# A change to a kernel

A Trainium2 kernel in raw Bass. Each change is traced through the code before it is run; then its result is given, and at the end why.

## The inputs

From the reference program:

~~~python
D_MODEL = 1024
BATCH = 1
SEQ = 1024
DEPTH = 1
DEC_BATCH = 8
DEC_SEQ = 8
PAST_LEN = 8192
PAGE_SIZE = 128
N_BRANCH = 4
W_BR = D_MODEL // 2
POOL_WINDOWS = (2, 4, 8, 16)
N_POOL_GROUPS = 4
POOL_GW = W_BR // N_POOL_GROUPS
POOL_PREV = max(POOL_WINDOWS) - 1
SCONV_K = 3
CCONV_K = 31
CHUNK = 128
N_SGU_GROUPS = 4
SGU_GW = W_BR // N_SGU_GROUPS
N_MEM = 256
N_XHEADS = 4
XHEAD_DIM = D_MODEL // N_XHEADS
D_FF = 4 * D_MODEL
EPS = 1e-6
SPLIT_POINTS = (W_BR, 2 * W_BR, 3 * W_BR, 4 * W_BR, 6 * W_BR, 8 * W_BR)
PROJ_W = 8 * W_BR + N_BRANCH * D_MODEL
kernel_name = 'gated_parallel_pool_conv_sgu_conformer_decoder_step'
~~~

The reference program's inputs, by name, type and shape:

~~~text
x_prompt: float32 [1, 1024, 1024]
x_sample: float32 [8, 8, 1024]
state_pool: float32 [1, 8, 15, 512]
state_sconv: float32 [1, 8, 2, 512]
state_cconv: float32 [1, 8, 30, 512]
cache_mem_k: float32 [1, 8, 256, 4, 256]
cache_mem_v: float32 [1, 8, 256, 4, 256]
mem_prompt: float32 [1, 256, 1024]
norm_mix_g: float32 [1, 1024]
w_in: float32 [1, 1024, 8192]
pool_w: float32 [1, 4, 128, 128]
pool_scale: float32 [1, 512]
sconv_w: float32 [1, 3, 512]
sgu_ln_g: float32 [1, 512]
sgu_ln_b: float32 [1, 512]
sgu_w: float32 [1, 4, 128, 128]
sgu_b: float32 [1, 4, 128]
cconv_w: float32 [1, 31, 512]
cconv_b: float32 [1, 512]
cconv_ln_g: float32 [1, 512]
cconv_ln_b: float32 [1, 512]
w_branch: float32 [1, 4, 512, 1024]
b_gate: float32 [1, 4, 1024]
w_mix_out: float32 [1, 1024, 1024]
norm_x_g: float32 [1, 1024]
norm_mem_g: float32 [1, 1024]
w_xq: float32 [1, 1024, 1024]
w_xk: float32 [1, 1024, 1024]
w_xv: float32 [1, 1024, 1024]
w_xo: float32 [1, 1024, 1024]
norm_ffn_g: float32 [1, 1024]
w_ff1: float32 [1, 1024, 4096]
w_ff2: float32 [1, 4096, 1024]
norm_f_g: float32 [1024]
~~~

## The kernel

This version passes the check below. Parts that the changes do not touch are left out, as marked.

~~~python
import itertools
from contextlib import ExitStack
import concourse.bass as bass
from concourse import mybir
F32 = mybir.dt.float32
F32R = mybir.dt.float32r
ALU = mybir.AluOpType
ACT = mybir.ActivationFunctionType
AX_X = mybir.AxisListType.X
P = 128
D_MODEL = 1024
SEQ = 1024
DEC_B, DEC_L = 8, 8
N_SAMPLE = DEC_B * DEC_L
T = SEQ + N_SAMPLE
W_BR = 512
KT = D_MODEL // P
# ... lines 18 to 75 left out
HT = T // 2
HC = HT // 2
HALVES = [slice(0, HT), slice(HT, T)]
PAIRS = KT // 2
# ... lines 80 to 88 left out
BLOCK2 = {1: "A11", 2: "A12", 7: "A11", 5: "A21", 6: "A11", 4: "A22", 3: "A12"}
# ... lines 90 to 103 left out
def raws_in(block, u):
    return 16 * u + (16 * (S_FF // 2) if block in ("A11", "A21") else 16 * (UG + 2))
def blocks_in(block, c, q):
    return raws_in(block, U1 + PAIRS * c + q)
def done(u, p):
    return 7 * UG + 7 * u + K_OF[p] + 1
def slot_free(u, p):
    return done(u - 1, p)
# ... lines 112 to 115 left out
def slot_given(x):
    return half_done(x - 5) if x >= 5 else done(U1 - 1, RING2[x])
def held_free(h):
    return product_done((h - 5) // 2) if h >= 5 else done(U1 - 1, HELD2[h])
# ... lines 120 to 155 left out
        at = divmod(n, 7) if n < 7 * U1 else n - 7 * U1
# ... lines 157 to 163 left out
ATTEND = {4 * G + 5 + 2 * dt + mt: (G, dt, (mt,)) for G in range(7) for dt in range(2) for mt in range(2)}
ATTEND.update({33 + dt: (7, dt, (0, 1)) for dt in range(2)})
ATTENDED = {u: (G, dt) for u, (G, dt, mts) in ATTEND.items() if mts[-1] == 1}
K_BANKS = [6, 7, 4, 5]
S_ORDER = [0, 4, 1, 5, 2, 6, 3, 7]
C_ROWS = 4
MADE = [(5, 0), (6, 0), (5, 1), (6, 1), (5, 2), (6, 2), (5, 3), (6, 3), (7, 0), (7, 1), (7, 2), (7, 3), (4, 0), (4, 3)]
MADE_POOL = [(4, 1), (4, 2)]
HI_OF = MADE[:8] + MADE_POOL + MADE[8:]
LO_OF = ([(6, 1), (6, 2), (6, 0), (6, 3)] + [(5, j) for j in range(4)] + [(7, j) for j in range(4)]
         + [(4, j) for j in (1, 2, 0, 3)])
Z_LANES = 3
NORM_ACT = 7
TAPS_D = {3: 7, 4: 6, 5: 7, 6: 6, 7: 5, 12: 4, 14: 3, 16: 4, 18: 7}
TAPS_CU = [(1, 8), (1, 9), (1, 9), (1, 9)]
TAPS_A = [6, 6, 5, 3]
TAPS_B = [6, 8]
assert sum(TAPS_D.values()) + 2 + sum(sum(t) for t in TAPS_CU) + sum(TAPS_A + TAPS_B) == CT * CCONV_K
class Chain:
    def __init__(self, eng, sem):
        self.eng, self.sem, self.n = eng, sem, 0
    def link(self, ins):
        self.n += 1
        ins.then_inc(self.sem, 1)
        self.eng.wait_ge(self.sem, self.n)
def build(nc, a, o, scratch):
    ctx = ExitStack()
    with ctx:
        _build(nc, a, o, scratch, ctx)
def _build(nc, a, o, scratch, ctx):
    base = nc.sbuf_base + (-nc.sbuf_base) % 32
    def at(name, shape, offset, dt=F32):
        return nc.alloc_sbuf_tensor_at(name, shape, dt, offset=base + offset)
    def S(name):
        return ctx.enter_context(nc.semaphore(name))
    Q = [REGION * i for i in range(5)]
    R1 = Q[2]
    o_w = 5 * REGION
    o_t = o_w + 6 * 4096
    o_c = o_t + 3 * TILE
    w_raw = at("w_raw", [P, 2, 1024], o_w)
    w_hi = at("w_hi", [P, 2, 1024], o_w + 8192, F32R)
    w_lo = at("w_lo", [P, 2, 1024], o_w + 16384, F32R)
    tmp = [at(f"tmp{i}", [P, T], o_t + i * TILE) for i in range(3)]
    ident = at("ident", [P, P], o_c)
    vec_b = at("vec_b", [P, VB_N * 4], o_c + 512)
    ones = at("ones", [P, 1], o_c + 768)
    warm = at("warm", [P, 1], R1 + 26880)
    assert o_c + 800 <= nc.sbuf_usable_end - base
    h_hi = at("h_hi", [P, KT, T], Q[0], F32R)
    h_lo = at("h_lo", [P, KT, T], Q[1], F32R)
    x_res = at("x_res", [P, KT, T], Q[0])
    xs_hi = at("xs_hi", [P, KT, T], Q[1], F32R)
    xs_lo = at("xs_lo", [P, KT, T], Q[2], F32R)
    area = {p: Q[1] + i * 4 * 2 * HT * 4 for p, i in {1: 0, 6: 1, 5: 2, 2: 4, 7: 5, 3: 6, 4: 7}.items()}
    opnd = {p: at(f"opnd{p}", [P, PAIRS, 2, HT], area[p], F32R) for p in ORDER}
    o_s = Q[1] + 3 * 4 * 2 * HT * 4
    slot_at = {1: o_s, 6: o_s + 4096, 5: o_s + 8192, 2: o_s + 12288,
               7: o_w + 16384, 3: o_w + 12288, 4: o_w + 20480}
    slot = {p: at(f"slot{p}", [P, 2, PAIRS, P], slot_at[p], F32R) for p in ORDER}
    opnd_f = {p: at(f"opnd_f{p}", [P, PAIRS, 2, HT], area[p]) for p in ORDER}
# ... lines 225 to 234 stand in the diff
    s_tmp = at("s_tmp", [P, 2, PAIRS, P], o_w + 8192)
    x_late = at("x_late", [P, KT // 2, T], area[3])
    x_back = at("x_back", [P, T], Q[0] + 7 * HT * 4)
    v_col, eps_v2 = vec_b[:, 0:9], vec_b[:, 16:25]
    stage = [at(f"stage{i}", [P, 7, HT], Q[0] + i * (REGION - 7 * HT * 4)) for i in range(2)]
    s1, u2 = tmp[2][:, HALVES[0]], tmp[2][:, HALVES[1]]
    u3, u4 = tmp[1][:, HALVES[0]], tmp[1][:, HALVES[1]]
    merged = at("merged", [P, KT, T], Q[4])
    br_hi = [at(f"br_hi{i}", [P, CT, T], Q[3 - i], F32R) for i in range(2)]
    br_lo = [at(f"br_lo{i}", [P, CT, T], Q[3 - i] + CT * TILE, F32R) for i in range(2)]
    mv_hi = at("mv_hi", [P, KT, T], Q[3], F32R)
    mv_lo = at("mv_lo", [P, KT, T], Q[4], F32R)
    slots_d = at("slots_d", [P, 5, EXT_D], R1)
    xn = at("xn", [P, 2, 1024], R1)
    x_gain = at("x_gain", [P, 2, 1024], R1 + 8192)
    ws_raw = at("ws_raw", [P, HEADS, P], R1 + 16384)
    bd_raw = at("bd_raw", [N_SAMPLE, HEADS, N_SAMPLE], R1 + 18432)
    cc_raw = at("cc_raw", [120, 2, W_BR], R1 + 19456)
    pl_raw = at("pl_raw", [120, W_BR], R1 + 23552)
    oA = R1 + 27200
    xring = at("xring", [P, 4, 1024], oA)
    ext_a = at("ext_a", [P, 2, EXT_A], oA)
    sums = at("sums", [P, 2, EXT_A], oA + 9792)
    pooled = at("pooled", [P, T], oA + 19584)
    mem_hi = at("mem_hi", [P, KT, N_MEM], oA + 16384, F32R)
    mem_lo = at("mem_lo", [P, KT, N_MEM], oA + 24576, F32R)
    kv_out = at("kv_out", [P, MT, W_BR], oA + 12288)
    tail_d = at("tail_d", [N_SAMPLE, 2, W_BR], oA + 8192)
    tail_a = at("tail_a", [N_SAMPLE, 2, W_BR], oA + 23936)
    tail_b = at("tail_b", [N_SAMPLE, 2, W_BR], o_t)
    v_out = at("v_out", [N_SAMPLE, W_BR], oA)
    oV = R1 + 59968
    v_tok = at("v_tok", [P, 9, W_BR], oV)
    b_h = at("b_h", [P, T], Q[4])
    ext_b = at("ext_b", [P, EXT_B], Q[4] + TILE)
    oR = R1 + 78464
    vring = at("vring", [P, 2, T], oR)
    oring = at("oring", [P, 2, T], oR + 2 * TILE)
    prod = at("prod", [P, DEC_B, DEC_L, CCONV_K], oR + 2 * TILE)
    oK = oR + 4 * TILE
    ws_t = at("ws_t", [P, HEADS, P], oK)
    bd_t = at("bd_t", [N_SAMPLE, HEADS, N_SAMPLE], oK + 2048)
    st_pool = at("st_pool", [P, CT, 120], oK + 3072)
    st_sc = at("st_sc", [P, CT, 16], oK + 4992)
    vec_a = at("vec_a", [P, VA_N * 4], oK + 5248)
    pool_wt = at("pool_wt", [P, CT, P], oK + 5888)
    small = at("small", [P, 128], oK + 7936)
    assert oK + 8448 <= 5 * REGION
    sc_raw = at("sc_raw", [16, W_BR], o_t)
    vec_raw = at("vec_raw", [VA_N + VB_N, W_BR], o_t + 2048)
    ln_g = at("ln_g", [P, W_BR], o_t)
    ln_b = at("ln_b", [P, W_BR], o_t + 2048)
    bias_s = at("bias_s", [P, HEADS, P], o_t + TILE)
    tailbuf = at("tailbuf", [P, CT, CCONV_H + N_SAMPLE], o_t + TILE + 2048)
    g_area = {5: Q[3], 6: Q[3] + 4 * 2 * HT * 4, 7: Q[2], 4: Q[2] + 4 * 2 * HT * 4}
    g_opnd = {p: at(f"g_opnd{p}", [P, PAIRS, 2, HT], g_area[p], F32R) for p in g_area}
    g_opnd_f = {p: at(f"g_opnd_f{p}", [P, PAIRS, 2, HT], g_area[p]) for p in g_area}
    g_slot_at = {1: oR + TILE, 6: oK, 2: Q[4], 3: Q[4] + TILE, 5: o_w + 4096, 7: o_w + 12288, 4: o_w + 20480}
    g_slot = {p: at(f"g_slot{p}", [P, 2, PAIRS, P], g_slot_at[p], F32R) for p in g_slot_at}
    g_slot_f = {p: at(f"g_slot_f{p}", [P, 2, PAIRS, P], g_slot_at[p]) for p in g_slot_at}
    g_raw = {b: at(f"g_raw_{b}", [P, PAIRS, P], o_w + ofs)
             for b, ofs in (("A11", 0), ("A12", 2048), ("A21", 8192), ("A22", 10240))}
# ... lines 297 to 319 left out
    y_t = [at("y_t0", [P, 4, D_MODEL], area[1]), at("y_t1", [P, 4, D_MODEL], area[5])]
    y_s = at("y_s", [P, D_MODEL], area[7])
    gf = at("gf", [P, D_MODEL], area[7] + 4096)
    junk = at("junk", [P, 2, D_MODEL], area[7] + 8192)
    fst = at("fst", [P, 3, 9], area[7] + 16384)
# ... lines 325 to 340 left out
    def gate_quarter(u, which):
        return gate_rows(u, int(which[0]) - 1)[:, HALVES[int(which[1]) - 1]]
    def gate_source(p):
        if p in (1, 2, 4):
            return g_raw[{1: "A11", 2: "A12", 4: "A22"}[p]][:, :, :]
        return {5: g_slot_f[5][:, 1, :, :], 6: g_slot_f[6][:, 1, :, :], 7: g_tmp[:, 0, :, :], 3: g_tmp[:, 1, :, :]}[p]
    def gate_operand(p, j):
        if p in g_opnd:
            return g_opnd[p][:, j, 0, :], g_opnd[p][:, j, 1, :]
        kt, cols = {1: (2 * j, HALVES[0]), 2: (2 * j + 1, HALVES[0]), 3: (2 * j + 1, HALVES[1])}[p]
        return h_hi[:, kt, cols], h_lo[:, kt, cols]
    def h_quarters(j):
        views = {}
        for e in range(2):
            for h in range(2):
                views["hi", e, h] = h_hi[:, 2 * j + e, HALVES[h]].bitcast(F32)
                views["lo", e, h] = h_lo[:, 2 * j + e, HALVES[h]].bitcast(F32)
        return views
    def gate_raw_in(block, u):
        return 16 * (u + 1) + {"A11": SETUP, "A21": VECTORS}.get(block, 0)
# ... lines 361 to 369 left out
    def w_source(p, u=1):
        if u == 0 and p in (3, 7):
            return {3: sum0_3, 7: sum0_7}[p][:, :, :]
        if p in (1, 2, 4):
            return (raw1 if u else raw0)[{1: "A11", 2: "A12", 4: "A22"}[p]][:, :, :]
# ... lines 375 to 381 left out
    def quarter(q, which):
        return x_res[:, 2 * q + (which > 20), HALVES[which % 10 - 1]]
# ... lines 384 to 391 left out
    def late_source(p, j):
        if p in (2, 3):
            return xs_tile(2 * j + 1)[:, HALVES[p - 2]]
        return x_res[:, 2 * j, HALVES[1 if p == 7 else 0]]
# ... lines 396 to 489 left out
    raw_blocks_in = {b: S(f"raw_{b}") for b in ("A12", "A22")}
    g_raw_in = {"A11": setup_in, "A21": vec_in, **raw_blocks_in}
    w_op_hi, w_op_lo, products_done = S("w_op_hi"), S("w_op_lo"), S("half_products_done")
    g_w_hi, g_w_lo, g_done = w_op_hi, w_op_lo, products_done
# ... lines 494 to 498 left out
    scaled, xs_hi_done, xs_lo_done, res_sq, sumsq = (
        S("scaled"), S("xs_hi_done"), S("xs_lo_done"), S("res_sq"), S("sumsq"))
# ... lines 501 to 516 left out
    x_t, late_hi, late_lo = S("x_t"), S("late_hi"), S("late_lo")
# ... lines 518 to 520 left out
    raw_in = {"A11": w_in_dram[0], "A21": w_in_dram[1], **raw_blocks_in}
# ... lines 522 to 564 left out
    def _(sp):
# ... lines 566 to 625 left out
        def gate_weights(block, u):
            if u == 0:
                sp.wait_ge(w_begun, S_GATE)
            elif block == "A11":
                sp.wait_ge(g_w_lo, gate_done(u - 1, 1))
                sp.wait_ge(g_sums, 4 * (u - 1) + SUM_OF[7])
            elif block == "A12":
                sp.wait_ge(g_w_lo, gate_done(u - 1, 2))
                sp.wait_ge(g_sums, 4 * (u - 1) + SUM_OF[3])
            elif block == "A21":
# ... lines 636 to 639 left out
            e, m = int(block in ("A12", "A22")), IN_G + 2 * u + int(block in ("A21", "A22"))
# ... lines 641 to 682 left out
        for u in range(UG):
            for block in ("A11", "A12", "A21", "A22"):
# ... lines 685 to 749 left out
        def raw_load(block, u):
            if u == 1:
                sp.wait_ge(*split_done(S_FF - 1))
            elif block == "A11":
                sp.wait_ge(w_op_lo, done(u - 1, 1))
                sp.wait_ge(w_sums, 4 * (u - 1) + SUM_OF[7])
            elif block == "A12":
                sp.wait_ge(w_op_lo, done(u - 1, 2))
                sp.wait_ge(w_sums, 4 * (u - 1) + SUM_OF[3])
            elif block == "A21":
                sp.wait_ge(w_sums, 4 * (u - 1) + SUM_OF[5])
            else:
                sp.wait_ge(w_sums, 4 * (u - 1) + SUM_OF[5])
                sp.wait_ge(w_op_lo, done(u - 1, 4))
            e, m = int(block in ("A12", "A22")), 2 * u + int(block in ("A21", "A22"))
            sp.dma_start(raw1[block][:, :, :], w_ff1[e][:, :, P * m:P * m + P]).then_inc(raw_in[block], 16)
        def block_load(block, c, q):
            if c == 1:
                k = {"A21": 3, "A22": 5, "A12": 6}.get(block)
                if k is None:
                    sp.wait_ge(w_sums, summed(6, q, 1))
                else:
                    sp.wait_ge(w_op_lo, half_done(x_of(k, q, 1)))
            elif block == "A11":
                sp.wait_ge(w_op_lo, 7 * (UG + U1))
                if q == 3:
                    sp.wait_ge(wino, done(U1 - 1, 3))
            elif block == "A12":
                if q == 0:
                    sp.wait_ge(wino, done(U1 - 1, 7))
# ... lines 780 to 782 left out
            else:
                sp.wait_ge(wino, done(U1 - 1, 3 if block == "A21" else 4))
            if c > 0 or q > 0:
                sp.wait_ge(raw_in[block], blocks_in(block, c, q) - 16)
            e, m = int(block in ("A12", "A22")), 2 * q + int(block in ("A21", "A22"))
# ... lines 788 to 793 left out
        def operand_load(i, r):
# ... lines 795 to 802 left out
            sp.dma_start(held_pair(i, r, 1).bitcast(F32),
                         hid_dram[u0:u0 + 2, :, HT * (p - 1):HT * p].rearrange("u p n -> p u n")).then_inc(
                             operand_in(i, r)[0], 16)
        def residual_load(half):
            if half == 0:
                sp.wait_ge(x2_out, 16 * 2 * KT)
                sp.wait_ge(w_op_lo, half_done(x_of(10, 3, 1)))
# ... lines 810 to 814 left out
        for u in range(1, U1):
            for block in ("A11", "A12", "A21", "A22"):
# ... lines 817 to 819 left out
        block_load("A11", 0, 0)
        for r in range(4):
            operand_load(0, r)
            if r == 1:
                block_load("A11", 0, 1)
        unit_store(U1 - 2)
        block_load("A11", 0, 2)
        operand_load(1, 0)
        operand_load(1, 1)
        block_load("A11", 0, 3)
        operand_load(1, 2)
        block_load("A12", 0, 0)
        operand_load(1, 3)
        unit_store(U1 - 1)
        block_load("A12", 0, 1)
        block_load("A12", 0, 2)
        block_load("A21", 0, 0)
        block_load("A12", 0, 3)
        operand_load(2, 0)
        operand_load(2, 1)
        block_load("A21", 0, 1)
        for i in range(1, I2):
# ... lines 842 to 844 left out
            if i == 1:
                block_load("A21", 0, 2)
                block_load("A21", 0, 3)
# ... lines 848 to 850 left out
            for q in range(4):
                if i == 1:
                    block_load("A22", 0, q)
                elif i == 3:
                    block_load("A21", 1, q)
                elif i == 5:
                    block_load("A11", 1, q)
                    block_load("A22", 1, q)
                elif i == 6:
                    block_load("A12", 1, q)
# ... lines 861 to 872 left out
    def _(pool):
# ... lines 874 to 975 left out
        def weight_lo(u, p):
            pool.wait_ge(w_op_hi, done(u, p))
            if p == 6:
                pool.wait_ge(w_sums, 4 * u + SUM_OF[3])
            add(slot[p][:, 1, :, :], w_source(p, u), slot[p][:, 0, :, :].bitcast(F32),
                ALU.subtract).then_inc(w_op_lo, 1)
# ... lines 982 to 984 left out
        a11, a12, a21, a22 = (raw0[b][:, :, :] for b in ("A11", "A12", "A21", "A22"))
        split_next(S_XO + 2)
        split_next(S_XO + 3)
        for block in ("A12", "A22"):
# ... lines 989 to 1004 left out
        a11, a12, a21, a22 = (raw1[b][:, :, :] for b in ("A11", "A12", "A21", "A22"))
        weight_lo(1, 1)
        for block in ("A11", "A21"):
# ... lines 1008 to 1010 left out
        pool.wait_ge(raw_in["A22"], raws_in("A22", 1))
        pool.wait_ge(w_sums, 4 + SUM_OF[7])
        add(w_source(6), sums_tmp(0), a22, ALU.add).then_inc(w_sums, 1)
        pool.wait_ge(raw_in["A12"], raws_in("A12", 1))
# ... lines 1015 to 1030 left out
        for x in range(X2):
# ... lines 1032 to 1034 left out
            add(out[:, 1, :, :], w2_block(BLOCK2[ORDER2[i % 7]], q, h), out[:, 0, :, :].bitcast(F32),
                ALU.subtract).then_inc(w_op_lo, 1)
    @block.tensor
    def _(pe):
# ... lines 1039 to 1327 left out
        product(N_Q, S_Q, xs_hi, xs_lo, arrive=(xs_lo_done, 0), signal=False)
# ... lines 1329 to 1426 left out
            for s in ((1, 2), (3, 4), (5, 6), (7,))[i]:
                turn_keys(s, 0)
                turn_keys(s, 1)
            if i < C_ROWS - 1:
                sample_scores(i)
        pe.wait_ge(ks_d, 7)
        product_chunk(N_XO + 1, S_XO + 1, 0, mv_hi, mv_lo, kts=range(0, 4), begun=2)
        sample_scores(C_ROWS - 1)
        product_chunk(N_XO + 1, S_XO + 1, 0, mv_hi, mv_lo, kts=range(4, 8), begun=2)
        product_chunk(N_XO, S_XO, 0, mv_hi, mv_lo)
        pe.wait_ge(sm_e, 2)
        for pair in range(2):
            for mt in range(MT):
                mm = tr(sample_turned(2 + 3 * pair, mt), p_s[:, pair * N_MEM + mt * P:pair * N_MEM + mt * P + P], ident[:, :])
        mm.then_inc(sm_t, 1)
        product_chunk(N_XO, S_XO, 1, mv_hi, mv_lo, kts=range(0, 4))
        pe.wait_ge(sm_pt, 4)
        for i in range(C_ROWS):
            for g in range(2):
                pe.wait_ge(*value_place(2 * i + g)[1:])
            for pair in range(2):
                for mt in range(MT):
                    for h in (2 * pair, 2 * pair + 1):
                        for g in range(2):
                            p0 = (4 * g + i) * P + ((h % 2) * 2 + mt) * 32
                            v0 = mt * D_MODEL + h * HEAD_DIM
                            mm = mmul(PS[sample_rows(h, g), 6 + pair, 0:HEAD_DIM], ptm[pair][:, p0:p0 + 32],
                                      value_place(2 * i + g)[0][:, v0:v0 + HEAD_DIM],
                                      start=(i == 0 and mt == 0), stop=(i == C_ROWS - 1 and mt == 1))
        mm.then_inc(so_ready, 1)
        product_chunk(N_XO, S_XO, 1, mv_hi, mv_lo, kts=range(4, 8))
        pe.wait_ge(so_copied, 2)
        for pair in range(2):
            for dt in range(2):
                mm = tr(sample_turned(6 + pair, dt), p_s[:, pair * HEAD_DIM + dt * P:pair * HEAD_DIM + dt * P + P],
                        ident[:, :])
        mm.then_inc(so_t, 1)
        product_chunk(N_XO + 1, S_XO + 1, 1, mv_hi, mv_lo, begun=2)
        pe.wait_ge(so_lo, 1)
        product_chunk(N_XO, S_XO, 2, mv_hi, mv_lo).then_inc(ready[N_XO % 2], 1)
        product_chunk(N_XO + 1, S_XO + 1, 2, mv_hi, mv_lo, begun=2).then_inc(ready[(N_XO + 1) % 2], 1)
        products(N_XO, S_XO, 2, 6, mv_hi, mv_lo)
        product(N_XO + 6, S_XO + 6, mv_hi, mv_lo)
        product(N_XO + 7, S_XO + 7, mv_hi, mv_lo, used=moving_used)
        def variance_columns():
            take_aux("vcol")
            for t, (t0, tw) in enumerate(TOK_TILES):
                mm = tr(PS[0:tw, 7, 16 * t:16 * t + 16], tmp[0][0:16, t0:t0 + tw], ident[0:16, 0:16])
            mm.then_inc(aux_ready, 1)
        def bank_free(at):
            b, before = BANKS[at]
            if before is None:
                if b == 3:
                    pe.wait_ge(aux_drained, AUX["vcol"] + 1)
                else:
                    n = N_XO + (6 if b == 0 else 7)
                    pe.wait_ge(drained[n % 2], n // 2 + 1)
            elif isinstance(before, int):
                pe.wait_ge(taken, added(before))
            elif before[1] == 0:
                pe.wait_ge(s1_ready, before[0] + 1)
            else:
                pe.wait_ge(taken, 6 * before[0] + before[1])
        def operand_ready(p, j):
            if p in (1, 5, 6):
                pe.wait_ge(xs_lo_done, KT + 3 * j + {1: 1, 5: 2, 6: 3}[p])
            else:
                pe.wait_ge(late_lo, LATE.index((p, j)) + 1)
        for u in range(U1):
            for k, p in enumerate(ORDER):
                pe.wait_ge(w_op_lo, done(u, p))
                bank_free((u, k))
                for j in range(PAIRS):
                    if u == 0:
                        operand_ready(p, j)
                    wh, wl = slot[p][:, 0, j, :], slot[p][:, 1, j, :]
                    xh, xl = opnd[p][:, j, 0, :], opnd[p][:, j, 1, :]
                    for e, (w, x) in enumerate(((wh, xh), (wh, xl), (wl, xh))):
                        for c in range(2):
                            mm = mmul(product_of(u, p)[:, c, :], w, x[:, HC * c:HC * c + HC],
                                      start=(j == 0 and e == 0), stop=(j == PAIRS - 1 and e == 2))
                mm.then_inc(wino, 1)
                if u == 0 and k == 2:
                    square_sum("sum1", None, 2 * KT + 2)
                if u == 0 and k == 4:
                    sample_square_sum()
                if u == 0 and k == 5:
                    variance_columns()
        def first_rows(t):
            b = 4 + 2 * (t % 2)
            take_aux(f"yt{t}")
            if t == 0:
                pe.wait_ge(taken, added(T2 - PAIRS - 1))
            for m in range(KT):
                mm = tr(PS[:, b + m // 4, (m % 4) * P:(m % 4) * P + P], x_res[:, m, t * P:(t + 1) * P], ident[:, :])
            mm.then_inc(aux_ready, 1)
        def last_rows(name, ms, banks, sample_bank):
            take_aux(name)
            q = {"yA": 0, "yB": 1, "yC": 2, "yD": 3}[name]
            pe.wait_ge(taken, added(T2 - PAIRS + q))
            for m, b in zip(ms, banks):
                for t in range(4, 8):
                    tr(PS[:, b, (t - 4) * P:(t - 3) * P], x_res[:, m, t * P:(t + 1) * P], ident[:, :])
            for n, m in enumerate(ms):
                mm = tr(PS[0:N_SAMPLE, sample_bank, n * P:(n + 1) * P], x_res[:, m, SEQ:T], ident[:, :])
            mm.then_inc(aux_ready, 1)
        rows = {0: lambda: first_rows(0), 1: lambda: first_rows(1), 2: lambda: first_rows(2), 3: lambda: first_rows(3),
                4: lambda: last_rows("yA", (0, 1), (4, 5), 6), 5: lambda: last_rows("yB", (2, 3), (4, 5), 6),
                6: lambda: last_rows("yC", (4, 5, 7), (4, 5, 7), 6)}
        def final_rows(name, tiles, bank, half):
            take_aux(name)
            pe.wait_ge(*((c12_first, 1) if half == 0 else (taken, added(T2 - 1))))
            for n, t in enumerate(tiles):
                t0, tw = TOK_TILES[t]
                mm = tr(PS[0:tw, bank, n * P:(n + 1) * P], x_res[:, 6, t0:t0 + tw], ident[:, :])
            mm.then_inc(aux_ready, 1)
        for t in range(T2 - 1):
            i, q = divmod(t, PAIRS)
            bank_free(t)
            for j in range(2 * PAIRS):
                if q == 0 and j % 2 == 0:
                    pe.wait_ge(h_op_lo, 4 * i + j // 2 + 1)
                h = j // PAIRS
                if j % PAIRS == 0:
                    pe.wait_ge(w_op_lo, half_done(2 * t + h))
                w_slot, x = slot[RING2[(2 * t + h) % 5]], held(i, j)
                wh, wl = w_slot[:, 0, j % PAIRS, :], w_slot[:, 1, j % PAIRS, :]
                for e, (w, part) in enumerate(((wh, 0), (wh, 1), (wl, 0))):
                    for c in range(2):
                        mm = mmul(product2_of(t)[:, c, :], w, x[:, part, HC * c:HC * c + HC],
# ... lines 1557 to 1563 left out
        pe.wait_ge(w_op_lo, half_done(2 * t + 1))
# ... lines 1565 to 1578 left out
    def _(act):
# ... lines 1580 to 1837 left out
        def gate_hi(u, p):
# ... lines 1839 to 1846 left out
            if p in (1, 2, 4):
                block = {1: "A11", 2: "A12", 4: "A22"}[p]
# ... lines 1849 to 1953 left out
        with act.Fori(0, 2) as i:
            for j in range(2):
                query_hi(2 + j, N_Q + 2 + j, i)
        query_hi(6, N_Q + 6)
        for g in range(4):
            act.wait_ge(at_t, g + 1)
            copy(flat(kt_hi[:, 2 * g:2 * g + 2, :]), PS[:, K_BANKS[g], :]).then_inc(at_kh, 1)
        scale = HEAD_DIM ** -0.5
        def keys_turned_first(s):
            act.wait_ge(ks_t, 2 * s + 1)
            if s >= 4:
                act.wait_ge(ss_ready, (s - 4) // 2 + 1)
            copy(flat(kt_s[:, s % 4, 0:4, :]), flat(turn_banks(s, 0))).then_inc(ks_a, 1)
        for v in range(32 + 7):
            if v < 32:
                act.wait_ge(mx_ready, v + 1)
                if v >= 4:
                    act.wait_ge(pt_ready, v - 3)
                nc.scalar.activation(probs[:, v % 4, :], PS[:, v % 4, 0:N_MEM], ACT.Exp,
                                     bias=sm[:, 4 + v % 4:5 + v % 4], scale=scale,
                                     accum_out=sm[:, 8 + v % 4:9 + v % 4]).then_inc(e_ready, 1)
            if 1 <= v <= NORM_ACT:
                u = v - 1
                act.wait_ge(rs_ready, u + 1)
                copy(probs[:, u % 4, :], probs[:, u % 4, :], scale=sm[:, 12 + u % 4:13 + u % 4]).then_inc(p_ready, 1)
            if v == 34:
                keys_turned_first(0)
            if 2 <= v <= 33:
                u = v - 2
                G, c0 = u // 4, (u % 4) * P
                act.wait_ge(pt_ready, u + 1)
                if G >= 2:
                    act.wait_ge(pv_ready, 2 * (G - 1))
                copy(pt_hi[G % 2][:, :, c0:c0 + P],
                     PS[:, 4 + u % 2, 0:2 * P].rearrange("p (m t) -> p m t", m=2)).then_inc(pt_hi_done, 1)
            if v - 2 in ATTENDED:
                G, dt = ATTENDED[v - 2]
                h, t0 = G // 2, 512 * (G % 2)
                act.wait_ge(pv_ready, 2 * G + dt + 1)
                copy(mv_hi[:, 2 * h + dt, t0:t0 + 512], PS[:, 6 + dt, :]).then_inc(o_hi, 1)
        for s in range(1, DEC_B):
            keys_turned_first(s)
        act.wait_ge(sm_mx, 1)
        for pair in range(2):
            nc.scalar.activation(p_s[:, pair * N_MEM:(pair + 1) * N_MEM], PS[:, 6 + pair, 0:N_MEM], ACT.Exp,
                                 bias=sm[:, 20 + pair:21 + pair], scale=scale,
                                 accum_out=sm[:, 24 + pair:25 + pair]).then_inc(sm_e, 1)
        act.wait_ge(sm_t, 1)
        act.wait_ge(ptm_zero, 1)
        for g in range(2):
            copy(placed(ptm[0], 512 * g, C_ROWS), turned_columns(0, g)).then_inc(sm_pt, 1)
        act.wait_ge(so_ready, 1)
        act.wait_ge(sm_p, 1)
        copy(p_s[:, 0:HEAD_DIM], PS[:, 6, 0:HEAD_DIM], scale=sm[:, 28:29]).then_inc(so_copied, 1)
        act.wait_ge(so_t, 1)
        copy(sample_columns(mv_hi), both_turned()).then_inc(so_hi, 1)
        def late_operand_hi(i):
            p, j = LATE[i]
            if i == 0:
                act.wait_ge(moving_used, 5)
            if p in (4, 7) and j == 0:
# ... lines 2015 to 2021 stand in the diff
                act.wait_ge(wino, slot_free(u, p))
            elif p == 7:
                act.wait_ge(w_begun, S_FF)
            elif p in (3, 4):
                n = N_XO + 7
                act.wait_ge(ready[n % 2], n // 2 + 1)
            if p in (1, 2, 4):
                block = {1: "A11", 2: "A12", 4: "A22"}[p]
                act.wait_ge(raw_in[block if u else {"A11": "A12"}.get(block, block)], raws_in(block if u else "A12", u))
            else:
                act.wait_ge(w_sums, 4 * u + SUM_OF[p])
            copy(slot[p][:, 0, :, :], w_source(p, u)).then_inc(w_op_hi, 1)
        def weight2_hi(x):
            (i, q), h = divmod(x // 2, PAIRS), x % 2
            block = BLOCK2[ORDER2[i % 7]]
            act.wait_ge(wino, slot_given(x))
            if i % 7 in SUMS2:
                act.wait_ge(w_sums, summed(i, q, h))
            else:
                act.wait_ge(raw_in[block], blocks_in(block, i // 7, q))
            copy(slot[RING2[x % 5]][:, 0, :, :], w2_block(block, q, h)).then_inc(w_op_hi, 1)
        for block, sem in (("A11", "A12"), ("A21", "A22"), ("A22", "A22"), ("A12", "A12")):
            e, m = int(block in ("A12", "A22")), int(block in ("A21", "A22"))
            act.dma_start(raw0[block][:, :, :], w_ff1[e][:, :, P * m:P * m + P]).then_inc(raw_in[sem], 16)
        for m in range(KT):
            n, j = N_XO + m, m // 2
            if m == 1:
                weight_hi(0, 1)
            if m == 3:
                weight_hi(0, 6)
                weight_hi(0, 2)
# ... lines 2053 to 2058 stand in the diff
            nc.scalar.activation(tmp[2][:, :], x_res[:, m, :], ACT.Square).then_inc(res_sq, 1)
            if m == KT - 2:
                weight_hi(0, 7)
                weight_hi(0, 5)
            if m % 2 == 0:
                act.wait_ge(scaled, KT + m + 1)
                copy(opnd[1][:, j, 0, :], xs_tile(m)[:, HALVES[0]]).then_inc(xs_hi_done, 1)
                act.wait_ge(x_t, 4 * j + 1)
                copy(opnd[5][:, j, 0, :], opnd_f[5][:, j, 1, :]).then_inc(xs_hi_done, 1)
            elif m < KT - 1:
                act.wait_ge(x_t, 4 * j + 2)
                copy(opnd[6][:, j, 0, :], opnd_f[6][:, j, 1, :]).then_inc(xs_hi_done, 1)
            if m == KT - 2:
                for i in range(N_LATE_EARLY):
                    late_operand_hi(i)
                weight_hi(0, 3)
                weight_hi(0, 4)
        def p1_copied(u):
            act.wait_ge(wino, done(u, 1))
            if u == 0:
                act.wait_ge(sumsq, 10 + KT)
            else:
                act.wait_ge(s1_used, u)
            copy(two(s1), product_of(u, 1)).then_inc(s1_ready, 1)
        def operand_hi(i, r):
            act.wait_ge(*operand_in(i, r))
            copy(held_pair(i, r, 0), held_pair(i, r, 1).bitcast(F32)).then_inc(h_op_hi, 1)
        for i in range(N_LATE_EARLY, N_LATE_EARLY + 3):
            late_operand_hi(i)
        p1_copied(0)
        for i in range(N_LATE_EARLY + 3, N_LATE_EARLY + 6):
            late_operand_hi(i)
        for i in range(N_LATE_EARLY + 6, len(LATE)):
            late_operand_hi(i)
        weight_hi(1, 1)
        def variance(name, out, src):
            act.wait_ge(aux_ready, AUX[name] + 1)
            copy(out, src, scale=1.0 / D_MODEL, bias=EPS).then_inc(aux_drained, 1)
        def x_back_load(m):
            act.wait_ge(x2_out, 16 * (KT + m))
            if m == 0:
                act.wait_ge(late_lo, len(LATE))
            act.dma_start(x_back[:, :], x2_dram[m]).then_inc(gain_in[0], 16)
        def x_scaled_store(m):
            act.wait_ge(x_scaled, m + 1)
            act.dma_start(x2_dram[m], x_back[:, :]).then_inc(x2_out, 16)
        variance("sum1", tmp[0][:, 0:SEQ], flat(PS[:, 6:8, :]))
        variance("sum1s", tmp[0][:, SEQ:T], PS[:, 6, 0:N_SAMPLE])
        weight_hi(1, 6)
        weight_hi(1, 2)
        act.wait_ge(aux_ready, AUX["vcol"] + 1)
        columns = PS[:, 7, 0:9 * 16].rearrange("p (t c) -> p t c", c=16)[:, :, 0]
        copy(v_col[:, 0:8], columns[:, 0:8])
        copy(v_col[0:N_SAMPLE, 8:9], columns[0:N_SAMPLE, 8:9]).then_inc(aux_drained, 1)
        for u in range(U1 - 1):
            if u >= 1:
                weight_hi(u, 3)
                weight_hi(u, 4)
                p1_copied(u)
            if u >= 1:
                weight_hi(u + 1, 1)
                weight_hi(u + 1, 6)
# ... lines 2121 to 2210 left out
    def _(dve):
# ... lines 2212 to 2416 left out
        def gate_sum(u, p):
            a11, a12, a21, a22 = (g_raw[b][:, :, :] for b in ("A11", "A12", "A21", "A22"))
            if p == 7:
                for block in ("A11", "A21"):
# ... lines 2421 to 2424 left out
            elif p == 6:
                if u:
                    dve.wait_ge(g_done, gate_done(u - 1, 6))
                dve.wait_ge(g_raw_in["A22"], gate_raw_in("A22", u))
                dve.wait_ge(g_sums, 4 * u + SUM_OF[7])
                ins = v.tensor_tensor(gate_source(6), g_tmp[:, 0, :, :], a22, ALU.add)
            elif p == 3:
                dve.wait_ge(g_raw_in["A12"], gate_raw_in("A12", u))
# ... lines 2433 to 2451 left out
        def gate_t12(j):
# ... lines 2453 to 2459 left out
            t2 = g_opnd_f[6][:, j, 1, :]
# ... lines 2461 to 2464 left out
            link(v.tensor_tensor(t2, x["hi", 1, 1], t1, ALU.subtract))
            v.tensor_tensor(t2, t2, x["lo", 1, 1], ALU.add).then_inc(g_t_made, 1)
# ... lines 2467 to 2676 left out
        def residual_tiles(n0, row):
# ... lines 2678 to 2680 left out
            with dve.Fori(0, 4) as i:
                for j in range(2):
                    n = n0 + j
                    dve.wait_ge(ready[n % 2], i + (n // 2 + 1))
                    x_t = x_res[:, bass.ds(i * 2 + j, 1), :]
                    x_f = flat(x_t)
# ... lines 2687 to 2697 left out
                    v.tensor_tensor(flat(xs_lo[:, bass.ds(i * 2 + j, 1), :]), tmp[1][:, :],
                                    flat(xs_hi[:, bass.ds(i * 2 + j, 1), :]).bitcast(F32),
                                    ALU.subtract).then_inc(xs_lo_done, 1)
# ... lines 2701 to 2773 left out
                v.tensor_tensor(pt_lo[G % 2][:, :, c0:c0 + P],
                                PS[:, 4 + u % 2, 0:2 * P].rearrange("p (m t) -> p m t", m=2),
                                pt_hi[G % 2][:, :, c0:c0 + P].bitcast(F32), ALU.subtract).then_inc(pt_lo_done, 1)
            if w_ - 3 in ATTENDED:
                G, dt = ATTENDED[w_ - 3]
                h, t0 = G // 2, 512 * (G % 2)
                dve.wait_ge(o_hi, 2 * G + dt + 1)
                v.tensor_tensor(mv_lo[:, 2 * h + dt, t0:t0 + 512], PS[:, 6 + dt, :],
                                mv_hi[:, 2 * h + dt, t0:t0 + 512].bitcast(F32), ALU.subtract).then_inc(o_lo, 1)
        for g in range(2):
            masked_query(g)
        for s in range(1, DEC_B):
            keys_turned_last(s)
        dve.wait_ge(ss_ready, C_ROWS)
        link(v.tensor_reduce(sm[:, 16:18], PS[:, 6:8, 0:N_MEM], AX_X, ALU.max))
        v.tensor_scalar(sm[:, 20:22], sm[:, 16:18], -scale, None, ALU.mult).then_inc(sm_mx, 1)
        dve.wait_ge(sm_e, 2)
        v.reciprocal(sm[:, 28:30], sm[:, 24:26]).then_inc(sm_p, 1)
        dve.wait_ge(sm_t, 1)
        dve.wait_ge(ptm_zero, 2)
        for g in range(2):
            v.tensor_copy(placed(ptm[1], 512 * g, C_ROWS), turned_columns(1, g)).then_inc(sm_pt, 1)
        dve.wait_ge(so_ready, 1)
        dve.wait_ge(sm_p, 1)
        v.tensor_scalar(p_s[:, HEAD_DIM:2 * HEAD_DIM], PS[:, 7, 0:HEAD_DIM], sm[:, 29:30], None,
                        ALU.mult).then_inc(so_copied, 1)
        dve.wait_ge(so_hi, 1)
        v.tensor_tensor(sample_columns(mv_lo), both_turned(), sample_columns(mv_hi).bitcast(F32),
                        ALU.subtract).then_inc(so_lo, 1)
        def subtract_hi(lo, src, hi):
            return v.tensor_tensor(lo, src, hi.bitcast(F32), ALU.subtract)
        def x_operand_lo(p, j):
            dve.wait_ge(xs_hi_done, KT + 3 * j + {1: 1, 5: 2, 6: 3}[p])
            src = xs_tile(2 * j)[:, HALVES[0]] if p == 1 else opnd_f[p][:, j, 1, :]
            subtract_hi(opnd[p][:, j, 1, :], src, opnd[p][:, j, 0, :]).then_inc(xs_lo_done, 1)
        def late_operand_lo(i):
            p, j = LATE[i]
            dve.wait_ge(late_hi, i + 1)
            subtract_hi(opnd[p][:, j, 1, :], late_source(p, j), opnd[p][:, j, 0, :]).then_inc(late_lo, 1)
        v.memset(tmp[0][:, :], 0.0).then_inc(sumsq, 1)
        dve.wait_ge(sumsq, 10)
        for m in range(KT):
            n, j = N_XO + m, m // 2
            wait_ready(n)
            x_f, xs = x_res[:, m, :], xs_tile(m)
            gain = vec_b[:, 4 * VB_FFN + m:4 * VB_FFN + m + 1]
            for s, d in zip(pspans(n), spans(x_f)):
                ins = v.tensor_tensor(d, s, d, ALU.add)
            ins.then_inc(drained[n % 2], 1)
            dve.wait_ge(drained[n % 2], n // 2 + 1)
            def squares_summed():
                dve.wait_ge(res_sq, KT + m + 1)
                v.tensor_tensor(tmp[0][:, :], tmp[0][:, :], tmp[2][:, :], ALU.add).then_inc(sumsq, 1)
                dve.wait_ge(sumsq, 11 + m)
            if m < KT - 1:
                squares_summed()
                dve.wait_ge(x2_out, 16 * (m + 1))
            if m == KT - 2:
                dve.wait_ge(w_op_lo, done(0, 7))
            v.tensor_scalar(xs, x_f, gain, None, ALU.mult).then_inc(scaled, 1)
            dve.wait_ge(scaled, KT + m + 1)
            t1, t2 = opnd_f[5][:, j, 1, :], opnd_f[6][:, j, 1, :]
# ... lines 2836 to 2852 stand in the diff
                for i in range(3):
                    late_operand_lo(i)
        def p6_added(u):
            dve.wait_ge(wino, done(u, 6))
            dve.wait_ge(s1_ready, u + 1)
            v.tensor_tensor(two(u2), product_of(u, 6), two(s1), ALU.add).then_inc(taken, 1)
        def p7_added(u):
            dve.wait_ge(wino, done(u, 7))
            if u >= 1:
                dve.wait_ge(h_sq, 4 * u)
            dve.wait_ge(taken, 6 * u + 1)
            v.tensor_tensor(two(u3), product_of(u, 7), two(u2), ALU.add).then_inc(taken, 1)
            dve.wait_ge(taken, 6 * u + 3)
        def relu_squared(u, p, src):
            if p in (1, 2):
                if u < 2:
                    dve.wait_ge(x2_out, 16 * KT)
                    dve.wait_ge(late_lo, len(LATE))
                else:
                    dve.wait_ge(*unit_stored(u - 2))
            v.scalar_tensor_tensor(out=hidden(u, p), in0=src, scalar=0.0, in1=src, op0=ALU.max,
                                   op1=ALU.mult).then_inc(h_sq, 1)
        def hidden_11_added(u):
            dve.wait_ge(wino, done(u, 2))
            if u == 0:
                dve.wait_ge(late_lo, LATE.index((3, 3)) + 1)
            if u >= 1:
                dve.wait_ge(h_sq, 4 * u - 3)
            v.tensor_tensor(two(u4), product_of(u, 2), two(s1), ALU.add).then_inc(taken, 1)
            dve.wait_ge(taken, 6 * u + 2)
            dve.sem_inc(s1_used, 1)
        def hidden_11(u):
            hidden_11_added(u)
            relu_squared(u, 1, u4)
        def hidden_22_added(u):
            dve.wait_ge(wino, done(u, 5))
            if u >= 2:
                dve.wait_ge(*unit_stored(u - 2))
            else:
                dve.wait_ge(x2_out, 16 * KT)
            v.tensor_tensor(two(hidden(u, 3)), product_of(u, 5), two(u3), ALU.add)
            v.tensor_tensor(two(hidden(u, 5)), product_of(u, 5), two(u2), ALU.add).then_inc(taken, 1)
            dve.wait_ge(taken, 6 * u + 4)
        def hidden_22(u):
            hidden_22_added(u)
            relu_squared(u, 3, hidden(u, 3))
        def hidden_12(u):
            h12 = two(hidden(u, 5))
            dve.wait_ge(wino, done(u, 3))
            v.tensor_tensor(h12, product_of(u, 3), h12, ALU.add).then_inc(taken, 1)
            dve.wait_ge(taken, 6 * u + 5)
            relu_squared(u, 5, hidden(u, 5))
        def hidden_21(u):
            dve.wait_ge(wino, done(u, 4))
            v.tensor_tensor(two(u3), two(u3), product_of(u, 4), ALU.subtract).then_inc(taken, 1)
            dve.wait_ge(taken, 6 * u + 6)
            relu_squared(u, 2, u3)
        def hidden_sums(u):
            h11, h12, h21, h22 = (hidden(u, p) for p in (1, 5, 2, 3))
            dve.wait_ge(h_sq, 4 * u + 3)
            v.tensor_tensor(hidden(u, 7), h12, h22, ALU.subtract).then_inc(h_t, 1)
            dve.wait_ge(h_t, 4 * u + 1)
# ... lines 2915 to 2920 left out
        def weight_sum(u, p):
            a11, a12, a21, a22 = (raw1[b][:, :, :] for b in ("A11", "A12", "A21", "A22"))
            if p == 7:
                for block in ("A11", "A21"):
                    dve.wait_ge(raw_in[block], raws_in(block, u))
                dve.wait_ge(w_sums, 4 * u)
                dve.wait_ge(w_op_lo, done(u - 1, 7))
                ins = v.tensor_tensor(sums_tmp(0), a21, a11, ALU.subtract)
            elif p == 6:
                dve.wait_ge(wino, slot_free(u, 6))
                dve.wait_ge(raw_in["A22"], raws_in("A22", u))
                dve.wait_ge(w_sums, 4 * u + SUM_OF[7])
                ins = v.tensor_tensor(w_source(6), sums_tmp(0), a22, ALU.add)
            elif p == 3:
                dve.wait_ge(raw_in["A12"], raws_in("A12", u))
                dve.wait_ge(w_sums, 4 * u + SUM_OF[6])
                dve.wait_ge(w_op_lo, done(u - 1, 3))
# ... lines 2938 to 2942 left out
        def weight2_sum(i, q, h):
            c, k = divmod(i, 7)
            a11, a12, a21, a22 = (w2_block(b, q, h) for b in ("A11", "A12", "A21", "A22"))
            if k == 2:
                dve.wait_ge(w_op_lo, half_done(x_of(7 * c, q, h)))
                dve.wait_ge(raw_in["A21"], blocks_in("A21", c, q))
                ins = v.tensor_tensor(a11, a21, a11, ALU.subtract)
            elif k == 3:
                dve.wait_ge(raw_in["A22"], blocks_in("A22", c, q))
                dve.wait_ge(w_sums, summed(7 * c + 2, q, h))
                ins = v.tensor_tensor(a21, a21, a22, ALU.add)
            elif k == 4:
                dve.wait_ge(w_op_lo, half_done(x_of(7 * c + 2, q, h)))
                dve.wait_ge(w_sums, summed(7 * c + 2, q, h))
                ins = v.tensor_tensor(a11, a11, a22, ALU.add)
            else:
                dve.wait_ge(w_op_lo, half_done(x_of(7 * c + 4, q, h)))
# ... lines 2960 to 3097 left out
def kernel(**inputs):
# ... lines 3099 to 3109 left out
    scratch = {
# ... lines 3111 to 3114 left out
        "hid": nc.dram_tensor("hid_scratch", (U1, P, 7 * HT), F32).ap(),
# ... lines 3116 to 3119 left out
~~~

## The check

Each version is built for the chip and then run in the instruction-level simulator with its race detector on. The run must end, and the outputs must be finite and agree with the reference within bounds. A version can fail by a data race, a semaphore race, a deadlock, NaN or inf, wrong values, a read of memory that it has not written, or a refusal by the build. The simulator fills memory that was never written with NaN and refuses most reads of bytes that still belong to an earlier tile. The race detector takes semaphore waits and drains, with what follows from them, as order. Queue order serves between TensorE's matmuls and transposes, except in the row-tile case below; on another engine it does not order a compute instruction's write after an earlier compute instruction's read, whatever the distance. It also counts as data races, when nothing orders them, two engines on one PSUM bank and 32-partition quadrant, reads included; two matmuls from different row tiles of one tiling mode into one bank and quadrant; and two Pool instructions in which different Q7 cores both read or both write the same 16 partitions, the cores being counted from each operand's start partition. A wait on an engine's compute instruction covers its earlier compute instructions. Most reads of SBUF or PSUM bytes last written under another tensor's name are refused, padding included.

## Change 1, to the kernel above

~~~diff
--- before.py
+++ after.py
@@ -225,10 +225,10 @@
     slot_f = {p: at(f"slot_f{p}", [P, 2, PAIRS, P], slot_at[p]) for p in ORDER}
     raw1 = {b: at(f"raw1_{b}", [P, PAIRS, P], o_w + 2048 * i) for i, b in enumerate(("A11", "A12", "A21", "A22"))}
     row3 = 3 * 2 * HT * 4
-    raw0_at = {"A11": area[1] + row3, "A21": area[1] + row3 + 2048, "A12": area[5] + row3, "A22": area[6] + row3 + 2048}
+    raw0_at = {"A11": area[1] + row3, "A21": area[1] + row3 + 2048, "A12": area[5] + row3, "A22": area[6] + row3}
     raw0 = {b: at(f"raw0_{b}", [P, PAIRS, P], raw0_at[b]) for b in raw0_at}
     sum0_7 = at("sum0_7", [P, PAIRS, P], area[5] + row3 + 2048)
-    sum0_3 = at("sum0_3", [P, PAIRS, P], area[6] + row3)
+    sum0_3 = at("sum0_3", [P, PAIRS, P], area[6] + row3 + HT * 4)
     raw2_at = {"A11": [o_w + 4096 * q for q in range(4)], "A12": [o_w + 16384] + [o_t + 4096 * q for q in range(3)],
                "A21": [area[3] + 4096 * q for q in range(4)], "A22": [area[4] + 4096 * q for q in range(4)]}
     raw2 = {b: [at(f"raw2_{b}_{q}", [P, 2 * PAIRS, P], raw2_at[b][q]) for q in range(PAIRS)] for b in raw2_at}
@@ -2015,7 +2015,7 @@
                 n = N_XO + 7
                 act.wait_ge(ready[n % 2], n // 2 + 1)
             if p in (4, 7):
-                act.wait_ge(x_t, 4 * j + (3 if p == 7 else 4))
+                act.wait_ge(x_t, 4 * j + (3 if (p == 7) == (j < 3) else 4))
             copy(opnd[p][:, j, 0, :], late_source(p, j)).then_inc(late_hi, 1)
         def weight_hi(u, p):
             if u >= 1:
@@ -2053,6 +2053,7 @@
             act.wait_ge(drained[n % 2], n // 2 + 1)
             act.dma_start(x2_dram[m], x_res[:, m, :]).then_inc(x2_out, 16)
             if m == KT - 1:
+                act.wait_ge(w_op_lo, done(0, 4))
                 act.wait_ge(x_t, 4 * j + 2)
                 copy(opnd[6][:, j, 0, :], opnd_f[6][:, j, 1, :]).then_inc(xs_hi_done, 1)
             act.wait_ge(sumsq, 10 + m)
@@ -2836,17 +2837,32 @@
             if m % 2 == 0:
                 v.tensor_tensor(t1, xs[:, HALVES[1]], xs[:, HALVES[0]], ALU.subtract).then_inc(x_t, 1)
                 x_operand_lo(1, j)
+                if m == KT - 2:
+                    x_operand_lo(5, j)
             else:
                 even = x_res[:, m - 1, :]
                 if m == KT - 1:
-                    dve.wait_ge(w_op_lo, done(0, 4))
+                    dve.wait_ge(w_op_lo, done(0, 3))
                 v.tensor_tensor(t2, xs[:, HALVES[1]], t1, ALU.subtract).then_inc(x_t, 1)
-                v.tensor_tensor(even[:, HALVES[1]], even[:, HALVES[1]], xs[:, HALVES[1]], ALU.subtract).then_inc(x_t, 1)
-                dve.wait_ge(x_t, 4 * j + 3)
-                v.tensor_tensor(even[:, HALVES[0]], t2, xs[:, HALVES[0]], ALU.subtract).then_inc(x_t, 1)
-                dve.wait_ge(x_t, 4 * j + 4)
-                x_operand_lo(5, j)
-                x_operand_lo(6, j)
+                def operand_7():
+                    v.tensor_tensor(even[:, HALVES[1]], even[:, HALVES[1]], xs[:, HALVES[1]],
+                                    ALU.subtract).then_inc(x_t, 1)
+                def operand_4():
+                    v.tensor_tensor(even[:, HALVES[0]], t2, xs[:, HALVES[0]], ALU.subtract).then_inc(x_t, 1)
+                if m < KT - 1:
+                    operand_7()
+                    dve.wait_ge(x_t, 4 * j + 3)
+                    operand_4()
+                    dve.wait_ge(x_t, 4 * j + 4)
+                    x_operand_lo(5, j)
+                    x_operand_lo(6, j)
+                else:
+                    dve.wait_ge(x_t, 4 * j + 2)
+                    operand_4()
+                    dve.wait_ge(x_t, 4 * j + 3)
+                    x_operand_lo(6, j)
+                    operand_7()
+                    dve.wait_ge(x_t, 4 * j + 4)
             if m == KT - 1:
                 squares_summed()
             if m == KT - 2:
~~~

### Trace

1. Hunks in order.
 - Layout: `raw0["A22"]` moves from `area[6] + row3 + 2048` to `area[6] + row3`; `sum0_3` moves from `area[6] + row3` to `area[6] + row3 + HT * 4`.
 - ACT `late_operand_hi`: the `x_t` threshold for p 4 and 7 changes at j = 3.
 - ACT at m = KT-1: a new wait `w_op_lo >= done(0, 4)` before the hi copy of `opnd[6]`.
 - DVE at m = KT-2 = 6: `x_operand_lo(5, j)` is now issued in the even branch.
 - DVE at m = 7: the wait becomes `done(0, 3)`; operand 4 is made before operand 7; `x_operand_lo(6, j)` falls between them; the `x_operand_lo(5, j)` call is gone for this m. For m = 1, 3, 5 the order is as before.

2. Layout in bytes. T = 1088, HT = 544, so HT*4 = 2176 and one operand row (hi, lo) is 4352. row3 = 13056. An area holds 4*4352 = 17408.
 - `raw0` and `sum0_3` are [P, 4, 128] F32, 2048 bytes each.
 - New A22: 13056..15104 in area 6, inside the hi half of row 3 (13056..15232).
 - New `sum0_3`: 15232..17280, inside the lo half (15232..17408), within the area.
 - The two do not overlap, and both offsets are multiples of 32. No total grows.
 - What stood in those bytes during attention is in lines left out. The printed part shows that ACT loads A22 after `act.wait_ge(so_t, 1)`, late in that phase.

3. Does the t2 write at m = 7 still hit live weight data? t2 is `opnd_f[6][:, 3, 1, :]`, bytes 15232..17408, which now covers only `sum0_3`.
 - Readers of `sum0_3`: `weight_hi(0, 3)` on ACT, and `weight_lo(0, 3)` on Pool, which waits `w_op_hi` at `done(u, p)`.
 - `dve.wait_ge(w_op_lo, done(0, 3))` is met only after Pool's read, and Pool's read follows ACT's.
 - `weight_hi` is called in the order 1, 6, 2, 7, 5, 3, 4, so the count for p = 3 comes after those of 1, 6, 2, 7, 5. The narrower wait covers what t2 overwrites.

4. Who protects A22 now? It lies under the hi half, written by ACT's `copy(opnd[6][:, j, 0, :], ...)` at m = 7. The new `act.wait_ge(w_op_lo, done(0, 4))` stands before that copy, and p = 4 is the last user in the printed order.
 - Can this wait block for ever? Pool's lo for p = 4 needs `weight_hi(0, 4)`, which ACT issues at the end of its m = 6 pass, ahead of the new wait. DVE previously waited for the same value at m = 7. No cycle shows.

5. `x_t` counts. Per j: t1 gives 4j+1, t2 gives 4j+2.
 - j = 0 (m = 0, 1): operand 7 gives 3, operand 4 gives 4. ACT: p = 7, `(True) == (True)`, threshold 3; p = 4, threshold 4. They agree.
 - j = 2: operand 7 gives 11, operand 4 gives 12; again they agree.
 - j = 3: t1 gives 13, t2 14, operand 4 15, operand 7 16. ACT: p = 7, `True == False`, else branch, 12+4 = 16; p = 4, `False == False`, 12+3 = 15. Consistent with the swapped order.

6. Reordered m = 7 writes. operand_4 writes `even[:, HALVES[0]]`, which DVE's `x_operand_lo(1, 3)` may have read earlier. `dve.wait_ge(x_t, 4 * j + 2)` is met by t2, which DVE issued after that read, and a wait on an engine's compute instruction covers its earlier compute instructions.
 - operand_4 reads t2, then `x_operand_lo(6, 3)` overwrites it. The wait for 4j+3 = 15 stands between, and `xs_hi_done >= 8+9+3 = 20` says that ACT has copied hi.
 - operand_7 touches the other half of `even`, whose t1 read is long covered by the `scaled` and `x_t` waits.

7. `xs_lo_done` order. PE `operand_ready` uses KT+3j+{1: 1, 5: 2, 6: 3}; for j = 3 that is 18, 19, 20. DVE increments: operand 1 at m = 6 gives 18, operand 5 at m = 6 gives 19, operand 6 at m = 7 gives 20. The mapping holds.
 - Does the moved call deadlock? It waits `xs_hi_done >= 8+9+2 = 19`, ACT's copy of `opnd[5]` hi at m = 6, which needs x_t 13 from t1, already issued. ACT reaches it after `weight_hi(0, 7)` and `weight_hi(0, 5)`; DVE's own wait for `done(0, 7)` already needed the first. No cycle is visible.

8. What does the moved call write, and who still needs those bytes? `x_operand_lo(5, 3)` does `subtract_hi(opnd[5][:, 3, 1, :], opnd_f[5][:, 3, 1, :], opnd[5][:, 3, 0, :])`. Both `opnd[5]` and `opnd_f[5]` are allocated at `area[5]` with the same shape, so the destination is the source's own bytes: row 3 lo, 15232..17408. It is an in-place subtraction, leaving t1 - hi(t1).
 - t1 is defined as `opnd_f[5][:, j, 1, :]`. At m = 7, j = 7 // 2 = 3, so t1 names the same bytes as at m = 6.
 - At m = 7 DVE runs `v.tensor_tensor(t2, xs[:, HALVES[1]], t1, ALU.subtract)`, reading t1.
 - At m = 1, 3, 5 the call `x_operand_lo(5, j)` still comes after t2, so those trips read an intact t1. On the last pair it now comes one trip earlier than t2.

9. Is t1 rewritten between the two? The only t1 write is in the `m % 2 == 0` branch, at m = 6, ahead of the moved call. Nothing at m = 7 recomputes it before t2. So t2 reads bytes whose last writer is `opnd5`, through the tensor `opnd_f5`.
 - The check refuses most reads of bytes last written under another tensor's name. The two are separate allocations with separate names, and t1 carries no view of `opnd[5]`.
 - The values would also be wrong: t2 would be xs_H1 minus the small residual lo instead of minus t1, which would spoil operands 6 and 4 for j = 3.

10. Could a race be reported ahead of this? The moved write and the t2 read are both on DVE. Between them DVE issues the m = 7 scaling and waits `scaled >= KT + m + 1`, which covers the earlier write. The read is ordered after it, hence deterministic. ACT's hi copy read t1 before the write, by the wait for 19.

11. Weighing. The layout, the threshold swap, the new ACT wait and the counts close on printed lines. The moved in-place subtraction does not: on every schedule t2 at m = 7 meets the bytes of `opnd5` under the name `opnd_f5`. The forecast is a refused read at that instruction. If the name rule did not catch it, finite wrong outputs would be expected instead, since operands 6 and 4 of one pair would be bad.

Verdict before the run: it reads memory that it has not written, or goes out of bounds (chance of passing: 3 in 100).

### Result

The version read memory that it had not written, or went out of bounds.

~~~text
RuntimeError: Attempt to read data for sbuf tensor opnd_f5_82 (id: 39) accessed memory that's potentially conflicting with
  - opnd5_68 (line 196, 
~~~

## Trying a fix

Steps 8 and 9 found it: the refused read through `opnd_f5_82` is t2's read of t1 at m = 7, and the conflicting `opnd5_68` is the moved `x_operand_lo(5, 3)`; the message is cut there. That subtraction must follow t2's read, with a wait.

~~~diff
--- before.py
+++ after.py
@@ -2838,6 +2838,4 @@
                 v.tensor_tensor(t1, xs[:, HALVES[1]], xs[:, HALVES[0]], ALU.subtract).then_inc(x_t, 1)
                 x_operand_lo(1, j)
-                if m == KT - 2:
-                    x_operand_lo(5, j)
             else:
                 even = x_res[:, m - 1, :]
@@ -2860,4 +2858,5 @@
                     dve.wait_ge(x_t, 4 * j + 2)
                     operand_4()
+                    x_operand_lo(5, j)
                     dve.wait_ge(x_t, 4 * j + 3)
                     x_operand_lo(6, j)
~~~

The wait for `x_t` 14 completes t2's read of t1 before the in-place write, and `xs_hi_done` 19 still covers ACT's copy. `xs_lo_done` keeps 18, 19, 20, and the swap of operands 4 and 7 stays. The remaining risk is the new layout, first exercised fully now: left-out Pool lines might still use `raw0_A22` or `sum0_3` in another order. That seems unlikely. Chance of passing: 86 in 100.

The patched version passed the check.

The run confirms that, with `x_operand_lo(5, j)` after t2, the layout, thresholds and waits pass together; no hunk was tested alone, and it was not run on a chip. The patch cures the fault: the wait for `x_t` 14 already stood there and covers t2's read. It gives up the early low part of operand 5 for j = 3, which is made at m = 7 again, still before operand 6's. Calling the left-out Pool order unlikely to matter was a guess.

## Why change 1 failed

The check's own rule decides the case: most reads of bytes last written under another tensor's name are refused, and DVE's read of t1 is one of them. In the starting kernel `x_operand_lo(5, j)` stood after t2 on every pair, behind the waits for `x_t` at `4 * j + 3` and `4 * j + 4`, so t1 had no reader left when its low part replaced it.

By the code, a chip would be harmed too (not run): t2 would be xs minus the low residue instead of xs minus t1, spoiling operands 6 and 4 of that pair.

The trace in hindsight. The forecast was right, and by the real cause: steps 8 and 9 decided it, and both hold.

The recount agrees: row3 13056, the halves at 13056 and 15232, `x_t` 13 to 16 and `xs_lo_done` 18 to 20. Steps 4 and 7 say only that no cycle was seen. The patched version keeps the layout, the `x_t` thresholds and the `done(0, 3)` and `done(0, 4)` waits and passes, which settles step 4 for the check. It drops the call at m = 6, so it does not test what step 7 says of a deadlock there; the order 18, 19, 20 for operands 1, 5 and 6 it keeps. Step 2 left the earlier contents of the moved buffers to unprinted lines, and step 6 relies on `xs_tile`, also unprinted. Step 11 therefore goes too far in saying that the layout closes on printed lines. The wrong-values fallback in step 11 was never run.

To carry over. When an in-place write is moved earlier, list every reader of the old value that still comes after it; across loop trips, compute the index on each trip (6 // 2 and 7 // 2 are both 3 here), and recount the semaphore values its consumers expect.
